# A change to a kernel

A Trainium2 kernel in raw Bass. Each change is traced through the code before it is run; then its result is given, and at the end why.

## The inputs

From the reference program:

~~~python
D_MODEL = 1024
BATCH = 1
SEQ = 2048
DEPTH = 1
DEC_BATCH = 1
DEC_SEQ = 64
PAST_LEN = 128
CHUNK = 64
MIX_WIDTH = D_MODEL
ATTN_WIDTH = MIX_WIDTH // 2
POOL_WIDTH = MIX_WIDTH - ATTN_WIDTH
HEAD_DIM = 64
N_HEADS = ATTN_WIDTH // HEAD_DIM
POOL_WINDOWS = (2, 4, 8, 16)
N_POOL_GROUPS = len(POOL_WINDOWS)
POOL_GROUP = POOL_WIDTH // N_POOL_GROUPS
POOL_HIST = max(POOL_WINDOWS) - 1
Q_BLOCK = 128
EPS = 1e-6
IN_COLS = 4 * ATTN_WIDTH + N_HEADS + 2 * POOL_WIDTH
kernel_name = "fox_pool_hybrid_stream_step"
_drawn_inputs = setup_inputs
def setup_inputs(seed: int = 0) -> dict:
    key = jax.random.key(seed)
    ks = jax.random.split(key, 20)
    f32 = jnp.float32
    D = D_MODEL
    nrm = lambda k, s: jax.random.normal(k, s, f32)
    return {
        "x_prompt": nrm(ks[0], (BATCH, SEQ, D)),
        "x_sample": nrm(ks[1], (DEC_BATCH, DEC_SEQ, D)),
        "c_prompt": nrm(ks[2], (BATCH, D)),
        "c_sample": nrm(ks[3], (DEC_BATCH, D)),
        "cache_k": nrm(ks[4], (DEPTH, DEC_BATCH, PAST_LEN, N_HEADS, HEAD_DIM)),
        "cache_v": nrm(ks[5], (DEPTH, DEC_BATCH, PAST_LEN, N_HEADS, HEAD_DIM)),
        "cache_logf": jax.nn.log_sigmoid(nrm(ks[6], (DEPTH, DEC_BATCH, PAST_LEN, N_HEADS)) + 2.0),
        "state_pool": nrm(ks[7], (DEPTH, DEC_BATCH, POOL_HIST, POOL_WIDTH)),
        "norm_g": 1.0 + 0.05 * nrm(ks[8], (DEPTH, D)),
        "w_ada": 0.3 * D ** -0.5 * nrm(ks[9], (DEPTH, D, 3 * D)),
        "b_ada": 0.02 * nrm(ks[10], (DEPTH, 3 * D)),
        "w_in": D ** -0.5 * nrm(ks[11], (DEPTH, D, IN_COLS)),
        "b_f": 0.1 * nrm(ks[12], (DEPTH, N_HEADS)),
        "w_pool": POOL_GROUP ** -0.5 * nrm(ks[13], (DEPTH, N_POOL_GROUPS, POOL_GROUP, POOL_GROUP)),
        "pool_scale": 1.0 + 0.1 * nrm(ks[14], (DEPTH, POOL_WIDTH)),
        "w_out": MIX_WIDTH ** -0.5 * nrm(ks[15], (DEPTH, MIX_WIDTH, D)),
        "final_g": 1.0 + 0.05 * nrm(ks[16], (D,)),
    }
def setup_inputs(seed=0):
    import zlib
    import numpy as np
    out = dict(_drawn_inputs(seed))
    spreads = {}
    factors = {'cache_k': 8.0, 'cache_v': 8.0, 'cache_logf': 8.0, 'state_pool': 8.0, 'pool_scale': 7.873}
    for name, (base, spread) in spreads.items():
        noise = np.random.default_rng([zlib.crc32(name.encode()), seed]).standard_normal(out[name].shape)
        drawn = base * np.exp(spread * noise) if base else spread * noise
        out[name] = __import__('jax').numpy.asarray(drawn.astype(out[name].dtype))
    for name, factor in factors.items():
        out[name] = (out[name] * factor).astype(out[name].dtype)
    return out
~~~

## The kernel

This version passes the check below. Parts that the changes do not touch are left out, as marked.

~~~python
from contextlib import ExitStack
import concourse.bass as bass
from concourse import mybir
F32 = mybir.dt.float32
F32R = mybir.dt.float32r
BF16 = mybir.dt.bfloat16
ALU = mybir.AluOpType
ACT = mybir.ActivationFunctionType
AX = mybir.AxisListType.X
P = 128
D = 1024
KT = D // P
SEQ = 2048
DEC = 64
# ... lines 15 to 20 left out
HIST = 15
A = 512
T = SEQ + DEC
TC = T + PAST
NQ = SEQ // P
# ... lines 26 to 33 left out
ROW_CP, ROW_CS, ROW_G, ROW_B, ROW_PS, NROWS = 0, 8, 16, 24, 48, 52
class Scope(ExitStack):
    def __init__(self, nc, tag):
        super().__init__()
        self.nc, self.tag = nc, tag
    def sb(self, name, shape, dt=F32):
        return self.enter_context(self.nc.sbuf_tensor(f"{self.tag}_{name}", shape, dt))
    def ps(self, name, shape, dt=F32):
        return self.enter_context(self.nc.psum_tensor(f"{self.tag}_{name}", shape, dt))
    def sem(self, name):
        return self.enter_context(self.nc.semaphore(f"{self.tag}_{name}"))
def raw(x):
    return x.bitcast(F32)
# ... lines 47 to 58 left out
        self.j, self.slot, self.turn = j, j % slots, j // slots
# ... lines 60 to 68 left out
ACC_RING, M_RING, F_RING, ROW_RING, HL_RING, D_RING = 5, 3, 2, 2, 2, 2
# ... lines 70 to 127 left out
K_CHUNKS = [ch.i for ch in TILE_CHUNKS if ch.tile.kind == "K"]
def stage_project(nc, io, keep, dram):
    ODD = [1.0 / n for n in (15, 13, 11, 9, 7, 5, 3)]
    NM = NT * HEADS
# ... lines 132 to 138 stand in the diff
            al = a.sb("al", [P, KT, T])
        hhi = s.sb("hhi", [P, KT, T], F32R)
        hlo = s.sb("hlo", [P, KT, T], F32R)
        st = s.sb("st", [P, 6, NT])
        sc = s.sb("silu", [P, 2 * KT])
        one_b = s.sb("one_b", [P, KT])
        fx = s.sb("fx", [P, HEADS, NT])
        lf = s.sb("lf", [P, NT + 1, HEADS])
        bfb = s.sb("bfb", [P, HEADS])
        pastf = s.sb("pastf", [P, HEADS])
        spt = s.sb("spt", [P, GROUPS, HIST])
        utail = s.sb("utail", [P, 2, GROUPS, HIST])
# ... lines 151 to 163 stand in the diff
            wraw = b.sb("wraw", [P, KT, P])
            whi, wlo = [None] * 2, [None] * 2
            for n in range(2):
                whi[n] = b.sb(f"whi{n}", [P, KT, P], F32R)
# ... lines 168 to 175 left out
            with Scope(nc, "fgt") as f:
# ... lines 177 to 181 left out
            gsc = b.sb("gsc", [P, T])
            sa = b.sb("sa", [P, HIST + 512])
            sb_ = b.sb("sb", [P, HIST + 512])
            dhi = [b.sb(f"dhi{n}", [P, 512], F32R) for n in range(D_RING)]
            dlo = [b.sb(f"dlo{n}", [P, 512], F32R) for n in range(D_RING)]
        with Scope(nc, "vps") as a:
            xps = [a.ps(f"xps{n}", [P, D]) for n in range(2)]
            with Scope(nc, "ada") as b:
                ada = [b.ps(f"acc{n}", [P, 512]) for n in range(4)]
            vps = [a.ps(f"vps{n}", [P, 2, 512]) for n in range(2)]
        acc = [s.ps(f"acc{n}", [P, 512]) for n in range(ACC_RING)]
# ... lines 193 to 202 stand in the diff
        v_out = [s.sem(f"v_out{n}") for n in range(2)]
        vs_out = [s.sem(f"vs_out{n}") for n in range(2)]
        names = ("wt_in", "wt_hi", "wt_lo", "full", "free_a", "free_d", "split_hi", "kf_ok", "m_done", "m_free", "wp_in", "wp_ok",
                 "early_ok", "ck_in", "sp_in", "f_step", "f_exp", "f_ok", "f_hi", "f_part", "f_out",
                 "d_step", "d_ok", "z_hi", "z_lo", "fill")
        (wt_in, wt_hi, wt_lo, full, free_a, free_d, split_hi, kf_ok, m_done, m_free, wp_in, wp_ok,
         early_ok, ck_in, sp_in, f_step, f_exp, f_ok, f_hi, f_part, f_out,
         d_step, d_ok, z_hi, z_lo, fill) = (s.sem(f"t_{n}") for n in names)
        of_out = [s.sem(f"of_out{n}") for n in range(F_RING)]
        row_out = [s.sem(f"row_out{n}") for n in range(ROW_RING)]
        hl_out = [s.sem(f"hl_out{n}") for n in range(HL_RING)]
        cols, ident = keep["cols"], keep["ident"]
        rows = ah[0:NROWS, KT - 1, 528:528 + P]
# ... lines 216 to 224 stand in the diff
        GATE_SLOT = (GATE_AT + 2) % 2
        ITEMS = NT + 1
        block = s.enter_context(nc.Block())
        def rows_of(t):
            return DEC if t == NQ else P
        def token_rows(name, t):
            return io[f"{name}_prompt"][0, 0, t * P:(t + 1) * P] if t < NQ else io[f"{name}_sample"][0, 0]
        def turn_slot(t):
            return t % 2 if t < GATE_AT + 2 else (t + 1) % 2
        def v_slot(t):
            return (t + 1) % 2
        def v_uses(t):
            return (t + 1) // 2
        def split_slots(t, even):
            v = vs[:, v_slot(t), :, :].rearrange("p (a g e) c -> p a g e c", a=2, e=2)
# ... lines 240 to 243 left out
        def v_full_of(t):
            return vf[:, v_slot(t), :].rearrange("p (a c) -> p a c", a=2)
        def u_pieces(c0, n):
            prompt = min(n, max(0, SEQ - c0))
            pieces = [(HIST + c0, 0, prompt)] if prompt else []
            return pieces + ([(U_DEC + HIST + c0 + prompt - SEQ, prompt, n - prompt)] if prompt < n else [])
        def k_blocks(ch):
            end = min(ch.n, SEQ - ch.c0)
# ... lines 252 to 277 left out
        def m_wait(eng, sem, key, ahead):
            eng.wait_ge(sem, M_USES[key].j + ahead)
        def store_v(sp, t):
            n, b = rows_of(t), v_slot(t)
            sp.wait_ge(vf_ok, t + 1)
            sp.dma_start(token_rows("v", t).rearrange("s h d -> s (h d)"), vf[0:n, b, :]).then_inc(v_out[b], 16)
            sp.wait_ge(vlo_ok, t + 2)
            sp.dma_start(dram["v"][t, 0:n, :], raw(vs[0:n, b, :, :]).rearrange("p h c -> p (h c)")).then_inc(vs_out[b], 16)
# ... lines 286 to 291 left out
        def store_chunk(sp, ch):
            t, cs = ch.tile, slice(ch.c0, ch.c0 + ch.n)
            if t.split:
                use = HL_USES[ch.i]
                name = "k" if t.kind == "K" else "q"
                sp.wait_ge(free_d, SPLIT_CHUNKS.index(ch.i) + 1)
                sp.dma_start(dram[name][t.g, 0, :, cs], raw(ohi[use.slot][:, 0:ch.n])).then_inc(hl_out[use.slot], 16)
                sp.dma_start(dram[name][t.g, 1, :, cs], raw(olo[use.slot][:, 0:ch.n])).then_inc(hl_out[use.slot], 16)
            elif t.kind == "AG":
                use = F_USES[ch.i]
                sp.wait_ge(free_a, PLAIN_CHUNKS.index(ch.i) + 1)
                sp.dma_start(dram["ag"][t.g, :, cs], of[use.slot][:, 0:ch.n]).then_inc(of_out[use.slot], 16)
        @block.sync
        def _(sp):
            small = [("c_prompt", ROW_CP, KT), ("c_sample", ROW_CS, KT), ("norm_g", ROW_G, KT),
                     ("b_ada", ROW_B, 24), ("pool_scale", ROW_PS, GROUPS)]
            for name, r, n in small:
                sp.dma_start(rows[r:r + n, :], io[name].rearrange("a (k p) -> (a k) p", p=P)).then_inc(rows_in, 16)
            for k in range(KT):
                sp.dma_start(slab[:, k, :], wada[:, k, 0:2 * D]).then_inc(ada_in[k], 16)
            for n, k in enumerate((slice(0, 4), slice(4, 8))):
# ... lines 313 to 325 stand in the diff
            for t in range(NT):
                if t == GATE_AT:
                    sp.wait_ge(g_ok, 2)
                    sp.dma_start(dram["gate"][:, :], grow).then_inc(g_out, 16)
# ... lines 330 to 332 left out
            sp.wait_ge(v_full, NT)
            sp.dma_start(of[F_USES["cache"].slot][:, :], io["cache_k"][0, 0].rearrange("s h d -> s (h d)")).then_inc(ck_in, 16)
            sp.dma_start(of[F_USES["state"].slot][0:HIST, :], io["state_pool"][0, 0]).then_inc(sp_in, 16)
            for kind, x in PROJECT_EVENTS:
# ... lines 337 to 341 left out
                elif kind == "state":
                    use = HL_USES["cache"]
                    m_wait(sp, m_free, ("cache", 0), 1)
                    for part, src in enumerate((ohi, olo)):
                        sp.dma_start(dram["k"][:, part, :, T:TC].rearrange("g p c -> p g c"),
                                     raw(src[use.slot][:, :]).rearrange("p (g c) -> p g c", g=PAIRS)).then_inc(hl_out[use.slot], 16)
# ... lines 348 to 350 left out
                    sp.dma_start(sa[:, 0:GROUPS * P].rearrange("p (g c) -> p g c", g=GROUPS),
                                 io["w_pool"][0].rearrange("g c d -> c g d")).then_inc(wp_in, 16)
                elif kind == "f_turn":
                    sp.wait_ge(f_ok, 1)
                    sp.dma_start(io["logf_prompt"][0, 0].rearrange("(t p) h -> p t h", p=P), lf[:, 0:NQ, :]).then_inc(f_out, 16)
                    sp.dma_start(io["logf_sample"][0, 0], lf[0:DEC, NQ, :]).then_inc(f_out, 16)
# ... lines 357 to 373 left out
                elif kind == "z":
# ... lines 375 to 377 left out
                    for part, src in enumerate((ohi, olo)):
                        sp.dma_start(dram["z"][part, PAIRS + g, :, p0:p0 + w], raw(src[use.slot][:, 0:w])).then_inc(hl_out[use.slot], 16)
                elif kind == "tails":
                    use = ROW_USES["tails", x]
                    m_wait(sp, m_free, ("tails", x), 1)
                    dst = io["pool_prompt"][0, 0] if x == 0 else io["pool_sample"][0, 0]
                    sp.dma_start(dst, row[use.slot][0:HIST, :]).then_inc(row_out[use.slot], 16)
# ... lines 385 to 387 left out
            for n in range(2):
                sp.wait_ge(hl_out[n], 32 * sum(1 for v in HL_USES.values() if v.slot == n))
                sp.wait_ge(of_out[n], 16 * sum(1 for k, v in F_USES.items() if v.slot == n and k not in ("cache", "state")
                                               and TILE_CHUNKS[k].tile.kind == "AG"))
                sp.wait_ge(row_out[n], 16 * sum(row_dmas(k) for k, v in ROW_USES.items() if v.slot == n))
        @block.gpsimd
        def _(pool):
            pool.memset(ident[:, :], 0.0).then_inc(const, 1)
            pool.memset(keep["mask"][:, :], 0.0).then_inc(const, 1)
            pool.memset(one[:, :], 1.0).then_inc(const, 1)
            pool.wait_ge(const, 3)
            pool.affine_select(out=ident[:, :], in_=ident[:, :], compare_op=ALU.not_equal, fill=1.0, base=0,
                               pattern=[[-1, P]], channel_multiplier=1).then_inc(const, 1)
            pool.affine_select(out=keep["mask"][:, :], in_=keep["mask"][:, :], compare_op=ALU.is_ge, fill=MASKED,
                               base=0, pattern=[[-1, P]], channel_multiplier=1).then_inc(const, 1)
            pool.affine_select(out=tri[:, :], in_=one[:, :], compare_op=ALU.is_ge, fill=0.0,
# ... lines 404 to 410 stand in the diff
            for t in range(NT):
                n = rows_of(t)
                pool.wait_ge(hi_ok, t + 1)
                pool.tensor_tensor(hlo[:, :, t * P:t * P + n], hf[:, t % 2, :].rearrange("p (k c) -> p k c", k=KT)[:, :, 0:n],
                                   raw(hhi[:, :, t * P:t * P + n]), ALU.subtract).then_inc(lo_ok, 1)
            for t in TILES:
                pool.wait_ge(wt_hi, t.n + 1)
                pool.tensor_tensor(wlo[t.n % 2][:, :, :], wraw[:, :, :], raw(whi[t.n % 2][:, :, :]),
                                   ALU.subtract).then_inc(wt_lo, 1)
        @block.tensor
        def _(pe):
            def turn(t):
                n, b = rows_of(t), turn_slot(t)
                pe.wait_ge(xn_ok, t + 1)
                if t == GATE_AT + 2:
                    pe.wait_ge(hf_ok, KT * t)
                elif t == GATE_AT + 3:
                    pe.wait_ge(g_ok, 2)
                elif t >= 2:
                    pe.wait_ge(hf_ok, KT * (t - 1))
                for k in range(KT):
# ... lines 432 to 443 stand in the diff
                pe.wait_ge(lo_ok, t + 1)
                if t >= 2:
                    pe.wait_ge(vlo_ok, t)
                ts = slice(t * P, t * P + n)
                for k in range(KT):
                    if t == 0:
                        pe.wait_ge(w_lo, k + 1)
                    for h, w in ((hhi, vhi_w), (hhi, vlo_w), (hlo, vhi_w)):
                        for half, (a0, a1) in enumerate(V_HALF):
                            mm = pe.matmul(vps[t % 2][0:n, half, 0:a1 - a0], h[:, k, ts], w[:, k, a0:a1],
                                           start=(k == 0 and h is hhi and w is vhi_w), stop=(k == KT - 1 and h is hlo))
                mm.then_inc(v_full, 1)
# ... lines 456 to 474 stand in the diff
                if t + 2 < NT:
                    turn(t + 2)
                value(t)
            for kind, x in PROJECT_EVENTS:
# ... lines 479 to 482 left out
                if kind == "chunk":
# ... lines 484 to 487 left out
                    if before in SPLIT_CHUNKS:
                        pe.wait_ge(free_d, SPLIT_CHUNKS.index(before) + 1)
                    elif before >= 0:
                        pe.wait_ge(free_a, PLAIN_CHUNKS.index(before) + 1)
                    out, cs = acc[x.i % ACC_RING][:, 0:x.n], slice(x.c0, x.c0 + x.n)
                    if x.i == ACC_RING - 1:
                        pe.wait_ge(vlo_ok, ITEMS)
                    for k in range(KT):
                        pe.matmul(out, w[0][:, k, :], hhi[:, k, cs], start=(k == 0), stop=False)
                        pe.matmul(out, w[1][:, k, :], hhi[:, k, cs], start=False, stop=False)
                        mm = pe.matmul(out, w[0][:, k, :], hlo[:, k, cs], start=False, stop=(k == KT - 1))
                    mm.then_inc(full, 1)
                elif kind == "cache":
                    pe.wait_ge(ck_in, 16)
                    pe.wait_ge(vlo_ok, ITEMS)
                    src = of[F_USES["cache"].slot]
                    for g in range(PAIRS):
                        mm = pe.transpose(bank[:, g * P:(g + 1) * P], src[:, g * P:(g + 1) * P], ident[:, :])
                    mm.then_inc(m_done, 1)
                elif kind == "state":
                    pe.wait_ge(sp_in, 16)
                    src = of[F_USES["state"].slot]
                    for g in range(GROUPS):
                        mm = pe.transpose(bank[:, 16 * g:16 * g + HIST], src[0:HIST, g * P:(g + 1) * P], ident[0:HIST, 0:HIST])
                    mm.then_inc(m_done, 1)
                elif kind == "f_sum":
                    pe.wait_ge(f_ok, 2)
                    NF = NQ * HEADS
                    for out, l, c in ((bank[:, 0:NF], lf[:, 0:NQ, :].rearrange("p t h -> p h t"), cum[:, 0:NQ, :].rearrange("p t h -> p h t")),
                                      (bank[:, NF:NF + 2 * HEADS], lf[:, NQ:NQ + 2, :], cum[:, NQ:NQ + 2, :])):
                        pe.matmul(out, tri[:, :], l, start=True, stop=False)
                        mm = pe.matmul(out, one[:, :], c, start=False, stop=True)
# ... lines 520 to 524 left out
                elif kind == "k_rows":
                    pe.wait_ge(kf_ok, K_CHUNKS.index(x.i) + 1)
                    src = of[F_USES[x.i].slot]
                    for b, (o, n) in enumerate(k_blocks(x)):
                        mm = pe.transpose(bank[0:n, b * P:(b + 1) * P], src[:, o:o + n], ident[:, :])
# ... lines 530 to 538 left out
                elif kind == "tails":
                    pe.wait_ge(d_ok, NP * GROUPS)
                    for g in range(GROUPS):
                        mm = pe.transpose(bank[0:HIST, g * P:(g + 1) * P], utail[:, x, g, :], ident[:, :])
                    mm.then_inc(m_done, 1)
        @block.scalar
        def _(act):
# ... lines 546 to 553 left out
            def square(t):
                n = rows_of(t)
                act.wait_ge(x_in[t % 2], 16 * (t // 2 + 1))
                if t >= 1:
                    act.wait_ge(sq, t)
                act.activation(junk[0:n, :], xt[0:n, t % 2, :], ACT.Square, accum_out=st[0:n, 0, t:t + 1]).then_inc(sq, 1)
            def root(t):
                n = rows_of(t)
                act.wait_ge(var, 2 * t + 2)
                act.activation(st[0:n, 3, t:t + 1], st[0:n, 2, t:t + 1], ACT.Sqrt).then_inc(rs, 1)
            def norm(t):
                n = rows_of(t)
                if t >= 2:
                    act.wait_ge(xturn, t - 1)
                act.wait_ge(nr, 3 * t + 3)
                act.activation(xn[0:n, t % 2, :], xt[0:n, t % 2, :], ACT.Copy, scale=st[0:n, 5, t:t + 1]).then_inc(xn_ok, 1)
                load_x(t + 2)
            def high(t):
# ... lines 572 to 575 left out
                act.activation(hhi[:, :, t * P:t * P + n], hf[:, t % 2, :].rearrange("p (k c) -> p k c", k=KT)[:, :, 0:n],
                               ACT.Copy).then_inc(hi_ok, 1)
            def values(t):
                n, b = rows_of(t), v_slot(t)
                if t >= 0:
                    src = vps[t % 2][0:n, :, 0:HALF]
                    act.wait_ge(v_full, t + 1)
                    if t >= 1:
                        act.wait_ge(v_out[b], 16 * (v_uses(t) - (b == 0)))
                    act.activation(v_full_of(t)[0:n], src, ACT.Copy).then_inc(vf_ok, 1)
                else:
                    act.wait_ge(cv_in, 16)
                    src = v_full_of(t)
                if t >= 1:
                    act.wait_ge(vs_out[b], 16 * v_uses(t))
# ... lines 591 to 596 stand in the diff
                    act.wait_ge(full, NCH * (n - 1))
                act.activation(whi[n % 2][:, :, :], wraw[:, :, :], ACT.Copy).then_inc(wt_hi, 1)
            load_x(0)
# ... lines 600 to 618 stand in the diff
            high(0)
            values(-1)
            for t in range(NT):
                if t + 3 < NT:
# ... lines 623 to 634 stand in the diff
            for kind, x in PROJECT_EVENTS:
                if kind == "weights":
                    weights(x)
                elif kind == "chunk":
                    t, src = x.tile, acc[x.i % ACC_RING][:, 0:x.n]
                    act.wait_ge(full, x.i + 1)
                    if t.kind in ("K", "AG"):
# ... lines 642 to 645 left out
                        elif before is not None and TILE_CHUNKS[before].tile.kind == "K":
                            m_wait(act, m_done, ("k_rows", before), 1)
                        elif before is not None:
                            act.wait_ge(of_out[use.slot], of_ags(use))
                    if t.kind == "K":
                        act.activation(of[use.slot][:, 0:x.n], src, ACT.Copy).then_inc(kf_ok, 1)
# ... lines 652 to 659 left out
                    elif t.kind == "U":
                        if x.c == 0 and t.g >= 1:
                            act.wait_ge(d_ok, NP * t.g)
                        for to, a0, n in u_pieces(x.c0, x.n):
                            last = act.activation(u[:, to:to + n], src[:, a0:a0 + n], ACT.Copy)
                        last.then_inc(free_a, 1)
                    if t.split:
                        use = HL_USES[x.i]
                        if use.turn:
                            act.wait_ge(hl_out[use.slot], 32 * use.turn)
                        act.activation(ohi[use.slot][:, 0:x.n], src, ACT.Copy, scale=SCALE if t.kind == "Q" else 1.0).then_inc(split_hi, 1)
# ... lines 671 to 688 left out
        def _(dve):
            def stats(t):
                n = rows_of(t)
                r = [st[0:n, i, t:t + 1] for i in range(6)]
                dve.wait_ge(sq, t + 1)
                dve.tensor_scalar(r[1], r[0], 1.0 / D, EPS, ALU.mult, ALU.add).then_inc(var, 1)
                dve.wait_ge(var, 2 * t + 1)
                dve.reciprocal(r[2], r[1]).then_inc(var, 1)
                dve.wait_ge(rs, t + 1)
                dve.tensor_scalar(r[4], r[3], r[3], r[1], ALU.mult, ALU.mult).then_inc(nr, 1)
                dve.wait_ge(nr, 3 * t + 1)
                dve.tensor_scalar(r[5], r[4], -0.5, 1.5, ALU.mult, ALU.add).then_inc(nr, 1)
                dve.wait_ge(nr, 3 * t + 2)
                dve.tensor_scalar(r[5], r[5], r[3], None, ALU.mult).then_inc(nr, 1)
# ... lines 703 to 713 left out
            def lows(t):
# ... lines 715 to 717 left out
                if t >= 0:
                    last = dve.tensor_tensor(fx[0:n, :, t], vps[t % 2][0:n, 0, HALF:HALF + HEADS], bfb[0:n, :], ALU.add)
                if t == NT - 1:
                    last.then_inc(f_step, 1)
                for d, x, hi in zip(split_slots(t, False), heads(src), split_slots(t, True)):
                    last = dve.tensor_tensor(d[0:n], x, raw(hi[0:n]), ALU.subtract)
                last.then_inc(vlo_ok, 1)
            def pool_part(g, p):
# ... lines 726 to 732 left out
                dve.wait_ge(free_a, PLAIN_CHUNKS.index(NCH * tile_of["U", g] + chunk) + 1)
# ... lines 734 to 741 left out
                while n < win_n:
                    dst = bufs[0]
                    step(dve.tensor_tensor(dst[:, 2 * n - 1:end], src[:, 2 * n - 1:end], src[:, n - 1:end - n], ALU.add))
                    src, n, bufs = dst, 2 * n, bufs[::-1]
# ... lines 746 to 749 left out
                step(dve.scalar_tensor_tensor(out=d, in0=src[:, HIST:end], scalar=1.0 / win_n, in1=here[:, HIST:end],
                                              op0=ALU.mult, op1=ALU.subtract))
                if p == NP - 1:
                    dve.tensor_copy(utail[:, 0, g, :], u[:, SEQ:SEQ + HIST])
# ... lines 754 to 757 left out
                dve.tensor_tensor(dlo[i % D_RING][:, 0:w], d, raw(dhi[i % D_RING][:, 0:w]), ALU.subtract).then_inc(d_ok, 1)
                dve.wait_ge(d_ok, i + 1)
            d_count = [0]
            tile_of = {(t.kind, t.g): t.n for t in TILES}
            dve.wait_ge(turned, 1)
# ... lines 763 to 784 stand in the diff
            dve.wait_ge(ab, 4)
            modulate(0)
            stats(3)
            modulate(1)
            lows(-1)
            dve.wait_ge(small_in, 32)
            dve.tensor_copy(lf[:, NT, :], pastf[:, :]).then_inc(f_ok, 1)
# ... lines 792 to 806 stand in the diff
            def step(ins):
                nonlocal count
                count += 1
                ins.then_inc(f_step, 1)
# ... lines 811 to 818 left out
            step(dve.tensor_scalar(q, e, 2.0, None, ALU.add))
# ... lines 820 to 823 left out
            for c in ODD:
                step(dve.scalar_tensor_tensor(out=q, in0=q, scalar=c, in1=sq_, op0=ALU.add, op1=ALU.mult))
            step(dve.scalar_tensor_tensor(out=q, in0=q, scalar=1.0, in1=e, op0=ALU.add, op1=ALU.mult))
            step(dve.scalar_tensor_tensor(out=lf[:, 0:NT, :], in0=q.rearrange("p (h t) -> p t h", t=NT), scalar=-2.0,
                                          in1=mn.rearrange("p (h t) -> p t h", t=NT), op0=ALU.mult, op1=ALU.add))
            for h in range(HEADS):
                last = dve.tensor_tensor_scan(cum[:, 1:NQ, h], one[:, 0:NQ - 1], lf[:, 0:NQ - 1, h], 0.0, ALU.mult, ALU.add)
            last.then_inc(f_ok, 1)
            for kind, x in PROJECT_EVENTS:
                if kind == "chunk" and x.tile.split:
                    use = HL_USES[x.i]
                    dve.wait_ge(split_hi, SPLIT_CHUNKS.index(x.i) + 1)
                    dve.scalar_tensor_tensor(out=olo[use.slot][:, 0:x.n], in0=acc[x.i % ACC_RING][:, 0:x.n],
                                             scalar=SCALE if x.tile.kind == "Q" else 1.0, in1=raw(ohi[use.slot][:, 0:x.n]),
                                             op0=ALU.mult, op1=ALU.subtract).then_inc(free_d, 1)
# ... lines 839 to 850 left out
                elif kind == "f_turn":
                    bank = mps[M_USES["f_turn", 0].slot]
                    dve.wait_ge(f_hi, 2)
                    for n, ps in ((0, slice(0, P)), (1, slice(0, 2 * HEADS))):
# ... lines 855 to 857 left out
                        last = dve.scalar_tensor_tensor(out=fr[ps, 2, n, :], in0=src, scalar=-1.0, in1=hi, op0=ALU.mult, op1=ALU.add)
# ... lines 859 to 906 left out
        self.index, self.head, self.groups = index, head, groups
        self.rows = slice(4 * groups[0], 4 * groups[-1] + 4)
        self.pair, self.e = divmod(head, 2)
# ... lines 910 to 917 left out
        self.step, self.c, self.row, self.m, self.part, self.w0, self.n = step, c, row, m, part, w0, n
# ... lines 919 to 926 left out
        self.step, self.q0, self.width, self.cols = step, q0, width, slice(q0, q0 + width)
# ... lines 928 to 1053 left out
def stage_finish(nc, io, keep, dram):
    KQ = DH + 4
    NB, NU, NO = len(BLOCKS), len(UNITS), len(OUTS)
    with Scope(nc, "att") as s:
# ... lines 1058 to 1135 left out
        def load_qk(sp, h):
            pair, e = divmod(h, 2)
# ... lines 1138 to 1250 left out
        def _(pe):
            for kind, x in ORDER["PE"]:
                st = x.step
                h, e = st.head, st.e
                if kind == "score":
# ... lines 1256 to 1265 left out
                    mm = pe.matmul(bank[0:x.m, 0:x.n], qb[e][:, q], kb[e][:, k], start=False, stop=not x.last)
                    if x.last:
                        mm = pe.matmul(bank[0:x.m, x.mask0:x.mask0 + x.m], keep["identb"][0:x.m, 0:x.m],
                                       keep["mask"][0:x.m, 0:x.m], start=False, stop=True)
                    mm.then_inc(s_full, 1)
                elif kind == "turn":
# ... lines 1272 to 1276 left out
                    if x.dec:
                        mm = pe.transpose(bank[0:x.keys, 0:DEC], weights(st, NQ, x.w0, x.keys), keep["ident"][0:DEC, 0:DEC])
                    else:
                        for t in range(x.skip // P, 4):
                            mm = pe.transpose(bank[:, t * P:(t + 1) * P], weights(st, 4 * x.c + t, x.w0, P),
                                              keep["ident"][:, :])
                    mm.then_inc(t_full, 1)
                elif kind == "value":
# ... lines 1285 to 1294 left out
                    for part in (whi, wlo):
                        mm = pe.matmul(bank[:, x.skip:x.width], vt[e][0:x.keys, x.tile, :],
# ... lines 1297 to 1301 left out
            for t, n in enumerate(W):
# ... lines 1303 to 1307 left out
                for k, halves_ in turns:
                    if t == 0:
                        pe.wait_ge(w_lo, k + 1)
                    for m in halves_:
                        cols = slice(m * 512, (m + 1) * 512)
# ... lines 1313 to 1315 left out
                        mm = pe.matmul(out, zl[b][:, k, 0:n], o_hi[:, k, cols], start=False, stop=(k == KT - 1))
# ... lines 1317 to 1319 left out
        def _(act):
# ... lines 1321 to 1350 left out
            for t, n in enumerate(W):
# ... lines 1352 to 1359 left out
                dst = io["y_prompt"][0, t * P:t * P + n, :] if t < NQ else io["y_sample"][0]
# ... lines 1361 to 1364 left out
        def _(dve):
# ... lines 1366 to 1408 left out
            for t, n in enumerate(W):
                b = t % 2
                which = 0 if t < NQ else 1
                for m in range(2):
                    cols = slice(m * 512, (m + 1) * 512)
# ... lines 1414 to 1416 left out
                for m in range(2):
                    cols = slice(m * 512, (m + 1) * 512)
# ... lines 1419 to 1439 left out
        def _(pool):
            for out in OUTS:
                if out.step.e == 0:
                    continue
                pair, cols = out.step.pair, out.cols
# ... lines 1445 to 1468 left out
def build(nc, io):
    dram = {n: nc.dram_tensor(f"scratch_{n}", s, F32, kind="Internal").ap() for n, s in _SCRATCH.items()}
    with Scope(nc, "keep") as s:
        keep = {
            "ident": s.sb("ident", [P, P]), "identb": s.sb("identb", [P, P], BF16), "mask": s.sb("mask", [P, P], BF16),
            "cols": s.sb("cols", [P, NROWS]),
            "shift": s.sb("shift", [P, KT, 2]), "scale": s.sb("scale", [P, KT, 2]),
# ... lines 1476 to 1478 left out
def kernel(**inputs):
# ... lines 1480 to 1483 left out
    arrays, io = {}, {}
    for name in _IN:
        a = np.ascontiguousarray(inputs[name])
        arrays[f"in_{name}"] = a
        io[name] = nc.dram_tensor(f"in_{name}", a.shape, mybir.dt.from_np(a.dtype), kind="ExternalInput").ap()
    for name, shape in _OUT:
        io[name] = nc.dram_tensor(f"out_{name}", shape, F32, kind="ExternalOutput").ap()
# ... lines 1491 to 1493 left out
~~~

## The check

Each version is built for the chip and then run in the instruction-level simulator with its race detector on. The run must end, and the outputs must be finite and agree with the reference within bounds. A version can fail by a data race, a semaphore race, a deadlock, NaN or inf, wrong values, a read of memory that it has not written, or a refusal by the build. The simulator fills memory that was never written with NaN and refuses most reads of bytes that still belong to an earlier tile.

## Change 1, to the kernel above

~~~diff
--- before.py
+++ after.py
@@ -132,7 +132,9 @@
     VC = A + HEADS
     HALF = A // 2
     V_HALF = ((0, HALF + HEADS), (HALF + HEADS, VC))
-    GATE_AT = 3
+    GATE_AT = 5
+    GATE_SLICES = (2, 2, 2, 1, 1)
+    POOL_SLABS = (1, 3)
     with Scope(nc, "prj") as s:
         with Scope(nc, "ini") as a:
             ah = a.sb("ah", [P, KT, T])
@@ -151,13 +153,19 @@
         early = s.sb("early", [P, GROUPS, HIST + 1])
         one = s.sb("one", [P, P])
         tri = s.sb("tri", [P, P])
+        c4 = s.sb("c4", [P, KT, 4], F32R)
+        mcol = s.sb("mcol", [P, 2, KT, 4])
         with Scope(nc, "val") as a:
             xt = a.sb("xt", [P, 2, D])
             xn = a.sb("xn", [P, 2, D])
+            with Scope(nc, "shi") as b:
+                slab_hi = [b.sb("hi0", [P, 2 * D], F32R)]
             hf = a.sb("hf", [P, 2, D])
             vhi_w = a.sb("vhi_w", [P, KT, VC], F32R)
             vlo_w = a.sb("vlo_w", [P, KT, VC], F32R)
             junk = a.sb("junk", [P, D], BF16)
+            with Scope(nc, "shi1") as b:
+                slab_hi.append(b.sb("hi1", [P, 2 * D], F32R))
             vf = a.sb("vf", [P, 2, 512])
             vs = a.sb("vs", [P, 2, HEADS, P], F32R)
         with Scope(nc, "til") as b:
@@ -193,10 +201,12 @@
         mps = [s.ps(f"mps{n}", [P, 512]) for n in range(M_RING)]
         names = ("rows_in", "const", "turned", "cols_ok", "silu_ok", "m_full", "m_row", "m_col", "ab", "g_in", "gb_in",
                  "g_full", "g_ok", "g_out", "small_in", "w_hi", "w_lo", "sq", "var", "rs", "nr", "xn_ok", "xturn", "hf_ok",
-                 "hi_ok", "lo_ok", "v_full", "vf_ok", "vhi_ok", "vlo_ok", "cv_in")
+                 "hi_ok", "lo_ok", "v_full", "vf_ok", "vhi_ok", "vlo_ok", "cv_in", "c_hi", "c_lo", "c_zero", "c_wide",
+                 "s_hi", "s_lo", "s_plo", "s_used", "m_sum", "gs_hi", "gs_lo", "g_low", "g_sum")
         (rows_in, const, turned, cols_ok, silu_ok, m_full, m_row, m_col, ab, g_in, gb_in,
          g_full, g_ok, g_out, small_in, w_hi, w_lo, sq, var, rs, nr, xn_ok, xturn, hf_ok,
-         hi_ok, lo_ok, v_full, vf_ok, vhi_ok, vlo_ok, cv_in) = (s.sem(n) for n in names)
+         hi_ok, lo_ok, v_full, vf_ok, vhi_ok, vlo_ok, cv_in, c_hi, c_lo, c_zero, c_wide,
+         s_hi, s_lo, s_plo, s_used, m_sum, gs_hi, gs_lo, g_low, g_sum) = (s.sem(n) for n in names)
         ada_in = [s.sem(f"ada_in{k}") for k in range(KT)]
         vw_in = [s.sem(f"vw_in{k}") for k in range(2)]
         x_in = [s.sem(f"x_in{n}") for n in range(2)]
@@ -216,9 +226,11 @@
         slab = al[:, :, 0:2 * D]
         graw = ah[:, :, D:2 * D]
         vraw = ah[:, :, 0:VC]
-        mrow = al[0:2, 0, 0:2 * D]
+        mrow = al[0:4, 0, 0:2 * D]
         grow = ah[0:2, 0, D:2 * D]
-        gate_b = al[0:2, 1, D:2 * D]
+        c34 = hhi[:, :, 7 * P:7 * P + 34]
+        g_tmp = ah[0:2, 1, D:2 * D]
+        gate_b = [x[0:2, :, SEQ:T] for x in (al, ah)]
         pair = sc[:, :].rearrange("p (w k) -> p k w", w=2)
         win = io["w_in"][0].rearrange("(k p) n -> p k n", p=P)
         wada = io["w_ada"][0].rearrange("(k p) n -> p k n", p=P)
@@ -313,13 +325,16 @@
                 sp.dma_start(vraw[:, k, 0:HALF], win[:, k, COL_V:COL_V + HALF]).then_inc(vw_in[n], 16)
                 sp.dma_start(vraw[:, k, HALF:HALF + HEADS], win[:, k, COL_F:COL_F + HEADS]).then_inc(vw_in[n], 16)
                 sp.dma_start(vraw[:, k, HALF + HEADS:VC], win[:, k, COL_V + HALF:COL_V + A]).then_inc(vw_in[n], 16)
-            sp.dma_start(vf[:, v_slot(-1), :], io["cache_v"][0, 0].rearrange("s h d -> s (h d)")).then_inc(cv_in, 16)
             sp.dma_start(bfb[:, :], io["b_f"][0].partition_broadcast(P)).then_inc(small_in, 16)
             sp.dma_start(pastf[:, :], io["cache_logf"][0, 0]).then_inc(small_in, 16)
             for k in range(0, KT, 2):
                 sp.dma_start(graw[:, k:k + 2, :], wada[:, k:k + 2, 2 * D:]).then_inc(g_in, 16)
             sp.wait_ge(m_full, 1)
-            sp.dma_start(gate_b, io["b_ada"][:, 2 * D:].partition_broadcast(2)).then_inc(gb_in, 16)
+            sp.dma_start(vf[:, v_slot(-1), :], io["cache_v"][0, 0].rearrange("s h d -> s (h d)")).then_inc(cv_in, 16)
+            for n in range(2):
+                bias = io["b_ada"][:, 2 * D + n * 512:2 * D + (n + 1) * 512]
+                for r in range(2):
+                    sp.dma_start(gate_b[n][r:r + 1], bias.rearrange("a (k c) -> a k c", k=KT)).then_inc(gb_in, 16)
             b = v_slot(-1)
             sp.wait_ge(vlo_ok, 1)
             sp.dma_start(dram["v"][NT, :, :], raw(vs[:, b, :, :]).rearrange("p h c -> p (h c)")).then_inc(vs_out[b], 16)
@@ -404,7 +419,11 @@
                                base=0, pattern=[[1, P]], channel_multiplier=-1).then_inc(const, 1)
             pool.wait_ge(const, 6)
             pool.tensor_copy(keep["identb"][:, :], ident[:, :]).then_inc(const, 1)
+            pool.memset(raw(c34), 0.0).then_inc(c_zero, 1)
             pool.memset(fx[:, :, :], 0.0).then_inc(fill, 1)
+            for n, k in enumerate(POOL_SLABS):
+                pool.wait_ge(s_hi, k + 1)
+                pool.tensor_tensor(hlo[:, k, 0:2 * D], slab[:, k, :], raw(slab_hi[k % 2][:, :]), ALU.subtract).then_inc(s_plo, 1)
             for g, w in enumerate(WINDOWS):
                 for t in range(HIST + 1):
                     pool.memset(early[:, g, t:t + 1], w / min(t + 1, w)).then_inc(early_ok, 1)
@@ -432,12 +451,15 @@
                     mm = pe.transpose(xps[b][:, k * P:k * P + n], xn[0:n, t % 2, k * P:(k + 1) * P], ident[0:n, 0:n])
                 mm.then_inc(xturn, 1)
             def gate():
-                pe.wait_ge(g_in, 64)
+                pe.wait_ge(c_wide, 2)
                 pe.wait_ge(hf_ok, KT * (GATE_AT + 1))
-                for n in range(2):
-                    for k in range(KT):
-                        mm = pe.matmul(xps[GATE_SLOT][0:2, n * 512:(n + 1) * 512], pair[:, k, :], graw[:, k, n * 512:(n + 1) * 512],
-                                       start=(k == 0), stop=(k == KT - 1))
+                for k in range(KT):
+                    pe.wait_ge(gs_lo, k + 1)
+                    for part in (hlo, hhi):
+                        for n in range(2):
+                            mm = pe.matmul(xps[GATE_SLOT][0:34, n * 512:(n + 1) * 512], c34[:, k, :],
+                                           part[:, k, D + n * 512:D + (n + 1) * 512],
+                                           start=(k == 0 and part is hlo), stop=(k == KT - 1 and part is hhi))
                 mm.then_inc(g_full, 1)
             def value(t):
                 n = rows_of(t)
@@ -456,19 +478,25 @@
             pe.wait_ge(rows_in, 80)
             pe.wait_ge(const, 4)
             pe.transpose(ada[0][:, 0:NROWS], rows[:, :], ident[0:NROWS, 0:NROWS]).then_inc(turned, 1)
-            pe.wait_ge(silu_ok, 1)
+            pe.wait_ge(c_lo, 1)
             for k in range(KT):
-                pe.wait_ge(ada_in[k], 16)
+                pe.wait_ge(s_hi, k + 1)
                 for n in range(4):
-                    mm = pe.matmul(ada[n][0:2, :], pair[:, k, :], slab[:, k, n * 512:(n + 1) * 512],
-                                   start=(k == 0), stop=(k == KT - 1))
-            mm.then_inc(m_full, 1)
-            turn(0)
+                    pe.matmul(ada[n][0:4, :], c4[:, k, :], slab_hi[k % 2][:, n * 512:(n + 1) * 512], start=(k == 0), stop=False)
+                if k in POOL_SLABS:
+                    pe.wait_ge(s_plo, POOL_SLABS.index(k) + 1)
+                else:
+                    pe.wait_ge(s_lo, k + 1 - sum(x < k for x in POOL_SLABS))
+                for n in range(4):
+                    mm = pe.matmul(ada[n][0:4, :], c4[:, k, :], hlo[:, k, n * 512:(n + 1) * 512], start=False, stop=(k == KT - 1))
+                mm.then_inc(m_full if k == KT - 1 else s_used, 1)
+                if k == KT - 3:
+                    turn(0)
+            turn(1)
             pe.wait_ge(m_row, 4)
             for n in range(2 * KT):
-                mm = pe.transpose(ada[0][:, 2 * n:2 * n + 2], mrow[:, n * P:(n + 1) * P], ident[0:2, 0:2])
+                mm = pe.transpose(ada[0][:, 4 * n:4 * n + 4], mrow[:, n * P:(n + 1) * P], ident[0:4, 0:4])
             mm.then_inc(m_col, 1)
-            turn(1)
             for t in range(NT):
                 if t == GATE_AT:
                     gate()
@@ -591,6 +619,11 @@
                 for d, x in zip(split_slots(t, True), heads(src)):
                     last = act.activation(d[0:n], x, ACT.Copy)
                 last.then_inc(vhi_ok, 1)
+            def gate_high(t):
+                if t == 0:
+                    act.wait_ge(g_in, 64)
+                for k in range(sum(GATE_SLICES[:t]), sum(GATE_SLICES[:t + 1])):
+                    act.activation(hlo[:, k, D:2 * D], graw[:, k, :], ACT.Copy).then_inc(gs_hi, 1)
             def weights(n):
                 act.wait_ge(wt_in, 16 * (n + 1))
                 if n >= 2:
@@ -600,19 +633,31 @@
             load_x(1)
             act.wait_ge(cols_ok, 1)
             act.activation(sc[:, :], cols[:, ROW_CP:ROW_CP + 2 * KT], ACT.Silu).then_inc(silu_ok, 1)
-            for t in range(2):
-                square(t)
-                root(t)
-                norm(t)
-            square(2)
-            root(2)
+            act.wait_ge(silu_ok, 1)
+            act.activation(c4[:, :, 0:2], pair, ACT.Copy).then_inc(c_hi, 1)
+            for k in range(KT):
+                act.wait_ge(ada_in[k], 16)
+                if k >= 2:
+                    act.wait_ge(s_used, k - 1)
+                act.activation(slab_hi[k % 2][:, :], slab[:, k, :], ACT.Copy).then_inc(s_hi, 1)
+                if k in (1, 3, 5):
+                    square(k // 2)
+                if k in (2, 4, 6):
+                    root(k // 2 - 1)
+                if k in (2, 4):
+                    norm(k // 2 - 1)
+            act.wait_ge(c_zero, 1)
+            act.wait_ge(c_lo, 1)
+            act.activation(c34[:, :, 0:2], raw(c4[:, :, 0:2]), ACT.Copy).then_inc(c_wide, 1)
+            act.activation(c34[:, :, 32:34], raw(c4[:, :, 2:4]), ACT.Copy).then_inc(c_wide, 1)
             for k in range(KT):
                 if k % 4 == 0:
                     act.wait_ge(vw_in[k // 4], 48)
+                if k == KT // 2:
+                    act.wait_ge(m_full, 1)
+                    for n in range(2):
+                        act.activation(mrow[:, n * 512:(n + 1) * 512], ada[n][0:4, :], ACT.Copy).then_inc(m_row, 1)
                 act.activation(vhi_w[:, k, :], vraw[:, k, :], ACT.Copy).then_inc(w_hi, 1)
-            act.wait_ge(m_full, 1)
-            for n in range(2):
-                act.activation(mrow[:, n * 512:(n + 1) * 512], ada[n][0:2, :], ACT.Copy).then_inc(m_row, 1)
             norm(2)
             square(3)
             root(3)
@@ -623,12 +668,19 @@
                     norm(t + 3)
                 if t + 1 < NT:
                     high(t + 1)
+                if t == GATE_AT:
+                    act.wait_ge(g_full, 1)
+                    for n in range(2):
+                        cs = slice(n * 512, (n + 1) * 512)
+                        act.activation(g_tmp[:, cs], xps[GATE_SLOT][32:34, cs], ACT.Copy).then_inc(g_low, 1)
                 if t + 4 < NT:
                     square(t + 4)
                     root(t + 4)
                 if t == NT - 2:
                     weights(0)
                 values(t)
+                if t < GATE_AT:
+                    gate_high(t)
             act.wait_ge(f_step, 3)
             act.activation(lx[:, 1, :], lx[:, 0, :], ACT.Exp, scale=-1.0).then_inc(f_exp, 1)
             mixed = 0
@@ -763,22 +815,33 @@
             dve.tensor_copy(cols[:, :], ada[0][:, 0:NROWS]).then_inc(cols_ok, 1)
             dve.wait_ge(cols_ok, 1)
             dve.tensor_scalar(one_b[:, :], cols[:, ROW_B + KT:ROW_B + 2 * KT], 1.0, None, ALU.add).then_inc(ab, 1)
-            stats(0)
-            stats(1)
-            stats(2)
+            dve.wait_ge(c_hi, 1)
+            dve.tensor_tensor(c4[:, :, 2:4], pair, raw(c4[:, :, 0:2]), ALU.subtract).then_inc(c_lo, 1)
             for k in range(KT):
+                if k not in POOL_SLABS:
+                    dve.wait_ge(s_hi, k + 1)
+                    dve.tensor_tensor(hlo[:, k, 0:2 * D], slab[:, k, :], raw(slab_hi[k % 2][:, :]), ALU.subtract).then_inc(s_lo, 1)
+                if k in (2, 4, 6):
+                    stats(k // 2 - 1)
+            for k in range(KT):
+                if k == KT // 2:
+                    dve.wait_ge(m_full, 1)
+                    for n in range(2, 4):
+                        dve.tensor_copy(mrow[:, n * 512:(n + 1) * 512], ada[n][0:4, :]).then_inc(m_row, 1)
                 dve.wait_ge(w_hi, k + 1)
                 dve.tensor_tensor(vlo_w[:, k, :], vraw[:, k, :], raw(vhi_w[:, k, :]), ALU.subtract).then_inc(w_lo, 1)
-            dve.wait_ge(m_full, 1)
-            for n in range(2, 4):
-                dve.tensor_copy(mrow[:, n * 512:(n + 1) * 512], ada[n][0:2, :]).then_inc(m_row, 1)
             dve.wait_ge(ab, 1)
             dve.wait_ge(m_col, 1)
-            cps = ada[0][:, 0:4 * KT].rearrange("p (a k w) -> p a k w", a=2, w=2)
+            dve.tensor_copy(mcol[:, :, :, :], ada[0][:, 0:8 * KT].rearrange("p (a k w) -> p a k w", a=2, w=4)).then_inc(m_sum, 1)
             wide = [P, KT, 2]
-            dve.tensor_tensor(keep["shift"][:, :, :], cps[:, 0], cols[:, ROW_B:ROW_B + KT].unsqueeze(2).broadcast_to(wide),
+            dve.wait_ge(m_sum, 1)
+            for a, dst in enumerate((keep["shift"], keep["scale"])):
+                dve.tensor_tensor(dst[:, :, :], mcol[:, a, :, 0:2], mcol[:, a, :, 2:4], ALU.add).then_inc(m_sum, 1)
+            dve.wait_ge(m_sum, 3)
+            dve.tensor_tensor(keep["shift"][:, :, :], keep["shift"][:, :, :], cols[:, ROW_B:ROW_B + KT].unsqueeze(2).broadcast_to(wide),
                               ALU.add).then_inc(ab, 1)
-            dve.tensor_tensor(keep["scale"][:, :, :], cps[:, 1], one_b[:, :].unsqueeze(2).broadcast_to(wide), ALU.add).then_inc(ab, 1)
+            dve.tensor_tensor(keep["scale"][:, :, :], keep["scale"][:, :, :], one_b[:, :].unsqueeze(2).broadcast_to(wide),
+                              ALU.add).then_inc(ab, 1)
             dve.wait_ge(ab, 3)
             dve.tensor_tensor(keep["scale"][:, :, :], keep["scale"][:, :, :],
                               cols[:, ROW_G:ROW_G + KT].unsqueeze(2).broadcast_to(wide), ALU.mult).then_inc(ab, 1)
@@ -792,15 +855,25 @@
             for t in range(NT):
                 if t == GATE_AT:
                     dve.wait_ge(g_full, 1)
-                    dve.wait_ge(gb_in, 16)
+                    dve.wait_ge(gb_in, 64)
                     for n in range(2):
                         cs = slice(n * 512, (n + 1) * 512)
-                        dve.tensor_tensor(grow[:, cs], xps[GATE_SLOT][0:2, cs], gate_b[:, cs], ALU.add).then_inc(g_ok, 1)
+                        dve.tensor_tensor(grow[:, cs].rearrange("p (k c) -> p k c", k=KT),
+                                          xps[GATE_SLOT][0:2, cs].rearrange("p (k c) -> p k c", k=KT), gate_b[n], ALU.add).then_inc(g_sum, 1)
+                    dve.wait_ge(g_sum, 2)
+                    for n in range(2):
+                        cs = slice(n * 512, (n + 1) * 512)
+                        dve.wait_ge(g_low, n + 1)
+                        dve.tensor_tensor(grow[:, cs], grow[:, cs], g_tmp[:, cs], ALU.add).then_inc(g_ok, 1)
                 if t + 4 < NT:
                     stats(t + 4)
                 if t + 2 < NT:
                     modulate(t + 2)
                 lows(t)
+                if t < GATE_AT:
+                    for k in range(sum(GATE_SLICES[:t]), sum(GATE_SLICES[:t + 1])):
+                        dve.wait_ge(gs_hi, k + 1)
+                        dve.tensor_tensor(hhi[:, k, D:2 * D], graw[:, k, :], raw(hlo[:, k, D:2 * D]), ALU.subtract).then_inc(gs_lo, 1)
             x = fx[:, :, :].rearrange("p h t -> p (h t)")
             ax, e, sq_, q, mn = (lx[:, i, :] for i in range(5))
             count = 1
~~~

### Trace

**Step 1. Inventory, in diff order.**
- Constants: `GATE_AT` 3→5, `GATE_SLICES` sums to 8, `POOL_SLABS` = (1, 3).
- SBUF: `c4` and `mcol` are kept; `hi0` is freed before `hf`, and `hi1` is freed before `vf`/`vs`.
- Semaphores: thirteen new names.
- Views: `mrow` has 4 rows; `c34`, `g_tmp` and a two-part `gate_b` are new.
- SP: the cache_v load moves behind `m_full`; four bias DMAs.
- Pool: memset of `c34`, low parts of slabs 1 and 3.
- PE: split gate (34 rows), split ada (4 rows), `turn(0)` inside the slab loop, `turn(1)` earlier, 4-wide transposes.
- ACT: `gate_high`, slab splits, `c34` fill, `g_tmp`.
- DVE: `c_lo`, `s_lo`, `mcol`, sums, `g_sum`, `gs_lo`.

**Step 2. Space.** `hhi`+`hlo` take 2·8·2112·4 = 135168 B. The small tensors are st 408, sc 64, one_b 32, fx 544, lf 576, bfb 32, pastf 32, spt 240, utail 480, early 256, one 512 and tri 512, in all 3688. New: c4 128, mcol 256. `val`: xt, xn, hf 24576; vhi_w+vlo_w 33280; junk 2048; vf 4096; vs 8192, in all 72192. Keep: 512+256+256+208+64+64 = 1360. The sum is 212792 B against about 208 KiB, so little remains. Padding to 32 B adds 40. The keep lines 1476-1478 and coarser padding are unseen. `hi1` (8192) is under vf+vs (12288). The `til` total cannot be formed. It fits narrowly on what is printed.

**Step 3. Aliases.** After `ini` closes, `hhi` lies on `ah` and `hlo` on `al`. So `slab` is `hlo` columns 0:2048, `graw` is `hhi` 1024:2048, `vraw` is 0:520, and `c34` is 896:930, inside token tile 7. `gate_b` is columns 2048:2112, tile 16. `rows` is k=7, 528:656. `c34` meets none of the live regions.

**Step 4. Slab pipeline.** Can `slab_hi[k % 2]` be overwritten early? At k=2 ACT waits `s_used` 1, from PE's last k=0 matmul, behind `s_lo` 1; the DVE read is covered too. At k=3 it waits 2, and PE k=1 waited `s_plo` 1, covering Pool. At k=7 it waits 6, PE k=5. `s_lo` targets for k = 0,2,4,5,6,7 are 1,2,3,4,5,6, matching six DVE increments. PE waits for the low part before reading `hlo[:, k]`, and ACT's read of the raw slab precedes `s_hi`. The in-place subtract uses identical addresses.

**Step 5. Does it stall?** ACT k=1 does `square(0)`; at k=2 it posts `s_hi` 3 and then waits in `root(0)` for `var` 2. DVE at k=2 needs `s_hi` 3, then runs `stats(0)`, which gets `rs` 1. `norm(0)` follows and loads tile 2. At k=4 and k=6 the pattern repeats with tiles 1 and 2, without a `norm` at k=6; `square(2)` at k=5 has its load from `norm(0)`. PE's `turn(0)` after k=5 needs `xn_ok` 1, posted at ACT k=2. `turn(1)` needs `xn_ok` 2, from ACT k=4. Pool only needs `s_hi` 2 and 4. No cycle.

**Step 6. Temporary buffers against their successors.** `hi0` lies under `hf`: `modulate(0)` follows `ab` 4, hence `m_col` and `m_full`. `hi1` lies under `vf` and part of `vs`: the cache_v DMA now follows `sp.wait_ge(m_full, 1)`, and `values(-1)` waits `cv_in`. The printed Pool prologue never fills `vs`. These reuses are ordered.

**Step 7. Ada result.** Rows 0:2 hold the hi coefficient products and rows 2:4 the lo ones. ACT copies banks 0-1 and DVE banks 2-3; separate banks. `m_row` reaches 4 before PE writes `ada[0]`. Sixteen transposes fill 64 columns, `8 * KT`, read as a=2, k=8, w=4. `mcol` is then added, 0:2 to 2:4, behind `m_sum` 1 and 3. `ab` still runs 1, 3, 4. First flags: `start=(k == 0)` occurs once per bank; the Trainium skill's PSUM page says later matmuls without it accumulate. `turn(0)` writes other banks.

**Step 8. `mrow` against `gate_high`.** Both touch `hlo[:, 0, D:2D]` in partitions 0:4. `gate_high(0)` follows `high(0)`, which consumes modulation made after `m_col`. Exact waits 572-575 are omitted, but `high(1)` and `values(0)` depend on `hf` and value matmuls through the same chain: `v_full` 1 needs `lo_ok` 1, from a modulated tile 0. Closed by that wait.

**Step 9. Gate preparation.** Slices are k 0-1, 2-3, 4-5, 6, 7 at t=0..4. ACT writes the high half into `hlo`, and DVE waits `gs_hi` k+1 before overwriting `graw` in `hhi`. All eight `gs_lo` exist before PE's t=5 finishes. `gate()` also needs `hf_ok` 48; `modulate(5)` is issued at DVE t=3. DVE at t=5 needs only `g_full`, and `modulate(6)` came at t=4. ACT's `norm(8)` needs `xturn` 7, satisfied by `turn(6)` at PE t=4. `high(6)` writes 768:896, just below `c34`; `high(7)` follows ACT's `g_full` wait. No stall.

**Step 10. Gate slot.** `GATE_SLOT` = 7 % 2 = 1. Turns 5, 6, 7, 8, 9 use slots 1, 0, 0, 1, 0. Turn 7 waits `hf_ok` 56 (tile 6 read); turn 8 waits `g_ok` 2, which follows both DVE and ACT readers; turn 9 waits 64. Consistent.

**Step 11. Gate operands and values.** `c34` is zeroed, then columns 0:2 and 32:34 are written after `c_zero` and `c_lo`; PE waits `c_wide` 2. Rows 0:2 and 32:34 carry hi and lo products, so ACT reads from legal start 32 and writes `g_tmp` at partition 0. Each of two banks starts once, at k=0 with `hlo`. Bias: four DMAs give 64; the n·512+k·64+c layout matches the rearranged `grow`. `grow` and `g_tmp` overlay already consumed weight columns. The zero fill goes through `raw()` into an F32R operand; zero is unchanged by rounding, though the Trainium skill does not say how a builder views that producer.

**Step 12. Simultaneous PSUM reads?** DVE reads `xps[GATE_SLOT][0:2]` and ACT `[32:34]` after the same `g_full`, possibly in one bank. The Trainium skill's PSUM page measures different quadrants of one bank as clean. Partition 32 starts quadrant 1, so this is not a conflict by that rule.

**Step 13. End of gate regions.** `high(8)` starts at column 1024, over `grow` and `g_tmp`. `modulate(8)` comes at DVE t=6, after both `g_ok` additions. The output DMA's `g_out` wait is not printed; SP issues it at t=5, before ACT's t=7 with no circular need. `gate_b` survives until tile 16.

**Step 14. Weighing.** No printed line produces a fault. The leftover risks are the narrow space margin, the raw zero fill, and the two-quadrant read. The riskiest new access is the cache_v write over `hi1`, closed by `sp.wait_ge(m_full, 1)`. The forecast is a pass.

Verdict before the run: it passes the check (chance of passing: 77 in 100).

### Result

The version passed the check.

## Why change 1 passed

A near version deadlocked:

~~~text
DeadlockException: Deadlock detected!
simulate(): machine quiescent with 43 timeline(s) still parked — deadlock:
  core 0 I-106: parked on SemWait { wait: SyncWait { sync_type: semaphore, id: 112, ant_name: Some("prj_g_ok"), wait_mode: sem_ge_imm, wait_value: Some(2), wait_reg: None }, receive_overhead_ns: 0 }
  core 0 I-1205: parked on SemWait { wait: SyncWait { sync_type: semaphore, id: 112, ant_name: Some("prj_g_ok"), wait_mode: sem_ge_imm, wait_value: Some(2), wait_reg: None }, receive_overhead_ns: 29 }
[cut]
~~~

From that version to this one:

~~~diff
--- before.py
+++ after.py
@@ -669,4 +669,9 @@
                 if t + 1 < NT:
                     high(t + 1)
+                if t == GATE_AT:
+                    act.wait_ge(g_full, 1)
+                    for n in range(2):
+                        cs = slice(n * 512, (n + 1) * 512)
+                        act.activation(g_tmp[:, cs], xps[GATE_SLOT][32:34, cs], ACT.Copy).then_inc(g_low, 1)
                 if t + 4 < NT:
                     square(t + 4)
@@ -674,9 +679,4 @@
                 if t == NT - 2:
                     weights(0)
-                if t == GATE_AT:
-                    act.wait_ge(g_full, 1)
-                    for n in range(2):
-                        cs = slice(n * 512, (n + 1) * 512)
-                        act.activation(g_tmp[:, cs], xps[GATE_SLOT][32:34, cs], ACT.Copy).then_inc(g_low, 1)
                 values(t)
                 if t < GATE_AT:
~~~

The riskiest place is the turn `t == GATE_AT` (5), where DVE and ACT now wait on each other. DVE runs `dve.wait_ge(g_low, n + 1)` and the `g_ok` additions before `stats(t + 4)`, that is `stats(9)`. ACT runs `root(9)`, whose `act.wait_ge(var, 2 * t + 2)` asks for `var` 20, which only `stats(9)` supplies.

In the near version the `g_tmp` copies came after `square(t + 4)` and `root(t + 4)`. ACT therefore stopped for `var` 20 before posting `g_low`, while DVE stopped for `g_low` before producing `var` 20. `g_ok` never reached 2. The message shows two instructions parked on `prj_g_ok` at 2; likely these are SP's gate store and PE's `turn(8)`, both victims. The message as cut does not print the ACT and DVE pair.

Here the copies with `.then_inc(g_low, 1)` stand before `square(t + 4)`. The ACT work printed before them needs `xturn` 7 from `turn(6)`, `nr` 27 from `stats(8)`, both issued at turn 4, and `g_full`. `high(6)` has unprinted waits, and `modulate(6)` is also issued at turn 4. The rule comes from the code: each engine takes its waits in program order, so a post must precede any wait that depends on it.

On a chip. No chip run of this version is shown, and a pass in the simulator leaves that open.

The trace in hindsight. The forecast was right, but the place where the near version failed was not closed. Step 9 is false: "DVE at t=5 needs only `g_full`". DVE also waits `gb_in` 64, `g_sum` 2, and `g_low` 1 and 2, and the `g_low` increments come from ACT. Its "No stall" therefore skipped the ACT and DVE exchange around `root(9)`; no later step compares `g_low` with `var` 20. Steps 10 and 13 treat the readers as ordered without checking that they can run.

The space total of 212792 B recounts correctly. The pass settles the build's space doubt and acceptance of the raw zero fill. For the two-quadrant read it shows only that the checker raised nothing. Steps 2, 8 and 13 rested partly on left-out lines.

To carry over. When a change makes two in-order engines exchange results inside a software-pipelined loop, list every wait each engine meets before its post in that turn, helper calls such as `root(t + 4)` included, and check that none depends on the other engine's work after its own wait.
